# A change to a kernel

A Trainium2 kernel in raw Bass. Each change is traced through the code before it is run; then its result is given, and at the end why.

## The inputs

From the reference program:

~~~python
D_MODEL = 1024
BATCH = 1
SEQ = 256
DEPTH = 2
CHUNK = 64
Q_BLOCK = 128
ROPE_THETA = 500000.0
NORM_EPS = 1e-6
N_MIXERS = 2
DA_HEADS = 8
DA_HEAD_DIM = D_MODEL // (2 * DA_HEADS)
DA_ROT = DA_HEAD_DIM // 4
MLA_HEADS = 16
MLA_Q_RANK = 384
MLA_KV_RANK = 256
MLA_NOPE = 64
MLA_ROPE = 32
MLA_V = 64
FFN_HIDDEN = 2816
CONV_WIDTH = 3
N_DA_LAYERS = (DEPTH + N_MIXERS - 1) // N_MIXERS
N_MLA_LAYERS = DEPTH // N_MIXERS
N_CONV_LAYERS = (DEPTH + N_MIXERS - 1) // N_MIXERS
N_ATTN_LAYERS = DEPTH // N_MIXERS
N_HEADS = 16
N_KV_HEADS = 4
HEAD_DIM = D_MODEL // N_HEADS
GROUP = N_HEADS // N_KV_HEADS
WINDOW = 128
BLOCK = 128
NEG_INF = -1e30
N_BUCKETS = 32
MAX_DISTANCE = 128
PEER_HEADS = 8
N_KEYS = 128
N_EXPERTS = N_KEYS * N_KEYS
PEER_TOPK = 16
QUERY_DIM = 256
SUB_DIM = QUERY_DIM // 2
PEER_CHUNK = 128
RMS_EPS = 1e-6
_drawn_inputs = setup_inputs
def setup_inputs(seed=0):
    out = dict(first_inputs(seed))
    for name, value in second_inputs(seed + 1).items():
        if name != "x":
            out[name + "_2"] = value
    return out
def setup_inputs(seed=0):
    import zlib
    import numpy as np
    out = dict(_drawn_inputs(seed))
    spreads = {}
    factors = {'attn_norm_g': 2.85,
     'ffn_norm_g': 4.421,
     'da_subln_g': 4.836,
     'mla_q_norm_g': 8.0,
     'mla_kv_norm_g': 8.0,
     'ffn_conv_b': 4.578,
     'final_norm_g': 4.127,
     'attn_norm_g_2': 8.0,
     'attn_sink_2': 8.0,
     'rel_bias_2': 8.0,
     'ffn_norm_g_2': 8.0,
     'peer_w_q_2': 3.814,
     'peer_subkeys_2': 3.816,
     'peer_u_2': 4.225,
     'peer_v_2': 3.794,
     'final_norm_g_2': 2.879}
    for name, (base, spread) in spreads.items():
        noise = np.random.default_rng([zlib.crc32(name.encode()), seed]).standard_normal(out[name].shape)
        drawn = base * np.exp(spread * noise) if base else spread * noise
        out[name] = __import__('jax').numpy.asarray(drawn.astype(out[name].dtype))
    for name, factor in factors.items():
        out[name] = (out[name] * factor).astype(out[name].dtype)
    return out
~~~

## The kernel

This version passes the check below. Parts that the changes do not touch are left out, as marked.

~~~python
from contextlib import ExitStack
import numpy as np
import concourse.bass as bass
from concourse import mybir
ALU = mybir.AluOpType
ACT = mybir.ActivationFunctionType
AX = mybir.AxisListType
F32 = mybir.dt.float32
F32R = mybir.dt.float32r
U32 = mybir.dt.uint32
P = 128
T = 256
TT = T // P
D = 1024
KD = D // P
# ... lines 16 to 84 left out
IN_X = TT * D // T
def program(nc, I, consts, hot, laid_columns, laid_rows, out):
# ... lines 87 to 134 left out
    with ExitStack() as ctx:
# ... lines 136 to 147 left out
        X = sb("X", [P, TT, D])
# ... lines 149 to 172 left out
        aside = nc.dram_tensor("x_aside", [P, TT, D], F32, kind="Internal").ap()
        dtab = nc.dram_tensor("rel_bias_table", [GQA_H, 512], F32, kind="Internal").ap()
        def view(start, *dims):
            n = 1
            for d in dims:
                n *= d
            a = arena[:, start:start + n]
            if len(dims) == 1:
                return a
            names = "abcd"[:len(dims)]
            return a.rearrange("p (" + " ".join(names) + ") -> p " + " ".join(names),
                               **{k: d for k, d in zip(names[1:], dims[1:])})
# ... lines 185 to 200 left out
        def S(name):
            if name not in sems:
                sems[name] = ctx.enter_context(nc.semaphore(name))
            return sems[name]
# ... lines 205 to 211 left out
        XS = view(30720, TT, D)
# ... lines 213 to 217 left out
        fing = view(26000, D)
        lam_sum = small[:, 0:2]
        lamt = small[:, 240:248]
        neg_lam = small[:, 4:5]
        ss = small[:, 8:16]
        rstd = small[:, 16:24]
        sinks = small[:, 24:40]
        neg_sinks = small[:, 40:56]
        subg = small[:, 56:57]
        nmax = small[:, 64:96].rearrange("p (s t) -> p s t", t=TT)
        twice = small[:, 96:128].rearrange("p (s t) -> p s t", t=TT)
        den = small[:, 96:128]
        rden = small[:, 128:160].rearrange("p (s t) -> p s t", t=TT)
        sink_e = small[:, 160:192]
        sst = small[:, 192:208]
        rst = small[:, 208:224]
        rst_root = small[:, 64:80]
        minus1 = small[:, 6:7]
        class Att:
            pass
        da = Att()
        da.name, da.nsub, da.nheads, da.e = "da", 2 * DA_H, DA_H, 2 * DA_DH
        da.scale = DA_DH ** -0.5
        da.nqt, da.nkt, da.rows = DA_H, DA_H, P
        qkv = view(0, TT, 3 * D)
        da.qsrc = lambda t, j: qkv[:, t, j * P:(j + 1) * P]
        da.ksrc = lambda t, j: qkv[:, t, D + j * P:D + (j + 1) * P]
        vda = view(24576, TT, DA_H, 2 * DA_DH + 1)
        da.v = lambda t, h: vda[:, t, h, :]
        da.qT, da.kT = view(6144, DA_H, T), [view(8192, DA_H, T), view(10240, DA_H, T)]
        da.S, da.PT = view(12288, 16, 384), view(18432, 4, 384)
# ... lines 249 to 255 stand in the diff
        mla.scale = MLA_DQK ** -0.5
        mla.nqt, mla.nkt, mla.rows = MLA_H, MLA_H, MLA_DQK
        proj = view(0, TT, MLA_IN)
        mq = view(1344, TT, MLA_H, MLA_DQK)
        mv = view(26944, TT, MLA_H, MLA_V + 1)
        mk = view(6464, TT, MLA_H, MLA_DQK)
        mla.qsrc = lambda t, j: mq[:, t, j, :]
        mla.ksrc = lambda t, j: mk[:, t, j, :]
        mla.v = lambda t, h: mv[:, t, h, :]
# ... lines 265 to 271 stand in the diff
        mla.ktmp = view(23872 + 1100, 2, TT, MLA_ROPE // 2)
        gqa = Att()
        gqa.name, gqa.nsub, gqa.nheads, gqa.e = "gqa", GQA_H, GQA_H, GQA_DH
        gqa.scale = GQA_DH ** -0.5
        gqa.nqt, gqa.nkt, gqa.rows = GQA_H // 2, GQA_KV, P
        gqkv = view(0, TT, (GQA_H + 2 * GQA_KV) * GQA_DH)
        kdup = view(3072, TT, GQA_KV, 2, GQA_DH)
        gqa.qsrc = lambda t, j: gqkv[:, t, j * P:(j + 1) * P]
# ... lines 280 to 286 stand in the diff
        gqa.place = lambda s: (s // 2, s // 4, s % 2)
        gbias = view(15360, 3, GQA_H, P)
        for a in (da, mla, gqa):
            a.ring = a.PT.shape[1]
            a.need = (lambda s: s) if a is mla else (lambda s: s // 2)
        for a in (da, mla):
            a.segs = [(0, 0, P), (1, P, T)]
            a.blocks = [(0, 0, 0), (1, 0, P), (1, 1, T)]
        gqa.segs = [(0, 0, T), (1, T, T)]
        gqa.blocks = [(0, 0, 0), (0, 1, P), (1, 0, T), (1, 1, T + P)]
        def new_pairs(a, s):
            last = a.need(min(s + 2, a.nsub - 1))
            return range(0 if s == 0 else a.need(min(s + 1, a.nsub - 1)) + 1, last + 1)
        def sums_at(t, s):
            q = t * 16 + s
            return q // 7, (q % 7) * 65
        def sums_in(b):
            n = min(7, 2 * 16 - 7 * b)
            return 7 * b, n, PS[:, b, 0:n * 65].rearrange("p (q e) -> p q e", e=65)
        rq = view(0, 16, T)
        rsc = view(4096, TT, 16, P)
        rsc2 = view(8192, TT, 16, P)
        skT = view(14336, 16, P)
        sv = view(16384, TT, 16, TOPK)
        si = view(16896, TT, 16, TOPK)
        sif = view(17408, TT, 16, TOPK)
        cand = view(17920, TT, PH, CAND)
        cand2 = view(22016, TT, PH, CAND)
        tv = view(26112, TT, PH, TOPK)
        tp = view(26368, TT, PH, TOPK)
        tpf = view(26624, TT, PH, TOPK)
# ... lines 318 to 350 left out
        def _(pe):
# ... lines 352 to 487 left out
            def attention(a, groups):
# ... lines 489 to 498 left out
                def pair(j):
                    free = [(aq, j + 1)] + ([(ak, len(a.kT) * (j + 1))] if j < a.nkt else [])
                    b = aux((nm, "qk", j), free, bank())
                    for t in range(TT):
                        i = pe.transpose(PS[0:a.rows, b, t * P:(t + 1) * P], a.qsrc(t, j), ident)
                        o = PS[0:a.rows, b, T + t * P:T + (t + 1) * P]
                        if j < a.nkt and a is gqa:
# ... lines 506 to 509 left out
                def scores(s):
                    qt, kt, c2 = a.place(s)
                    b = aux((nm, "s", s), [(am, 2 * s + 2)], bank())
                    pe.wait_ge(aq, qt + 1)
                    pe.wait_ge(ak, len(a.kT) * (kt + 1))
                    for t, c, n in a.segs:
                        i = pe.matmul(PS[:, b, c:c + n], a.qT[0:a.rows, qt, t * P:(t + 1) * P], a.kT[c2][0:a.rows, kt, 0:n],
                                      start=True, stop=True)
                    i.then_inc(aux_full, 1)
                def turn_weights(s):
                    pe.wait_ge(aw, s + 1)
                    b = aux((nm, "p", s), [(ap, s + 1)], bank())
                    for n, (_, _, c) in enumerate(a.blocks):
                        i = pe.transpose(PS[:, b, n * P:(n + 1) * P], a.S[:, s, c:c + P], ident)
                    i.then_inc(aux_full, 1)
                def values(s):
                    pe.wait_ge(ap, s + 1)
                    h = s // 2 if a is da else s
                    if a is da and s % 2 == 0 and h >= 2:
                        pe.wait_ge(S("da_o_read"), 2 * (h - 1))
                    for t in range(TT):
                        ks = [(n, kt) for n, (qt, kt, _) in enumerate(a.blocks) if qt == t]
                        b, c = (2 * (h % 2) + t, (s % 2) * (a.e + 1)) if a is da else sums_at(t, s)
                        for n, kt in ks:
                            i = pe.matmul(PS[:, b, c:c + a.e + 1], a.PT[:, s % a.ring, n * P:(n + 1) * P], a.v(kt, h),
                                          start=(kt == 0), stop=(n == ks[-1][0]))
                    i.then_inc(av, 1)
                if a is gqa:
                    b = aux((nm, "v"), [(S("v_turned"), 1)], bank())
                    for t in range(TT):
# ... lines 540 to 553 stand in the diff
                            pe.wait_ge(S("v_turned"), 1)
# ... lines 555 to 562 stand in the diff
            def peer(layer):
                B, G0 = plan[f"peer{layer}"]
                a0 = layer * P
                h_summed, a_made = S("h_summed"), S("a_made")
                h0 = (P - LEAD) * layer - LEAD
                def hidden(i, ex=0, exa=0):
                    n = u_block(layer, i)
                    pe.wait_ge(lo_made, made(n) + ex)
                    if i >= LEAD + 2:
                        pe.wait_ge(h_summed, h0 + i - 1 + exa)
                    elif layer:
                        pe.wait_ge(h_summed, P - LEAD)
                    s = n % RING
                    for k in range(KD):
                        if i == LEAD and k % 2 == 0:
                            pe.wait_ge(S("x_low"), 4 * layer + k // 2 + 1)
                        w = slice(k * P, (k + 1) * P)
                        both = PS[:, 6 + i % 2, :].rearrange("p (c t) -> p c t", c=2)
                        pe.matmul(both, hi[:, s, w], xx[:, :, k, :], start=k == 0, stop=False)
                        m = pe.matmul(both[:, 0, :], lo[:, s, w], xh[:, k, :], start=False, stop=k == KD - 1)
                    m.then_inc(split_used, 1)
                def values(i, ex=0, exa=0):
                    n = v_block(layer, i)
                    pe.wait_ge(lo_made, made(n) + ex)
                    pe.wait_ge(a_made, a0 + i + 1 + exa)
                    s = n % RING
                    for t in range(TT):
                        for h in range(2):
                            ts = slice(t * P, (t + 1) * P)
                            w = slice(h * 512, (h + 1) * 512)
                            m = mm3(PS[:, 2 * ((G0 + h) % 2) + t, :], Ah[:, i % 2, ts], Al[:, i % 2, ts],
                                    hi[:, s, w], lo[:, s, w], i == 0, i == P - 1)
                            if i == P - 1 and not (t and h):
                                m.then_inc(part_summed, 1)
                    m.then_inc(split_used, 1)
# ... lines 598 to 601 left out
                for i in range(4):
                    values(i)
                with pe.Fori(0, (LEAD - 6) // 4, 1) as it:
                    for i in range(4, 8):
                        values(i, it * 4, it * 4)
                values(LEAD - 2)
                for i in (LEAD, LEAD + 1):
                    hidden(i)
                    values(i - 1)
                with pe.Fori(0, (P - LEAD - 2) // 4, 1) as it:
                    for i in range(LEAD + 2, LEAD + 6):
                        hidden(i, it * 8, it * 4)
                        values(i - 1, it * 8, it * 4)
                values(P - 1)
# ... lines 616 to 713 left out
            turn("oda", lambda t, k: da.O[:, t, k * P:(k + 1) * P])
# ... lines 715 to 750 left out
            attention(mla, (G0, G0 + 1))
            acc_free[G0 - 2] = acc_free[G0 - 1] = [(S("mla_o_read"), 5)]
            pe.wait_ge(S("mla_o_made2"), 2)
            turn("omla", lambda t, k: mla.O[:, t, k * P:(k + 1) * P])
# ... lines 755 to 765 left out
            for layer in range(2):
                if layer:
# ... lines 768 to 771 left out
                    attention(gqa, (G0, G0 + 1))
                    acc_free[G0 - 2] = acc_free[G0 - 1] = [(S("gqa_o_read"), 5)]
                    pe.wait_ge(S("gqa_o_made2"), 2)
                    turn("ogqa", lambda t, k: gqa.O[:, t, k * P:(k + 1) * P])
# ... lines 776 to 781 left out
        def _(act):
# ... lines 783 to 794 left out
            def turned(name, gain, first=0):
                base, kcs = xt[name]
                for k in range(kcs):
# ... lines 798 to 802 left out
                    cp.activation(xh[:, first + k, :], PS[:, b, (k % 2) * T:(k % 2 + 1) * T], ACT.Copy,
                                  scale=sc).then_inc(xt_hi, 1)
            def norm(name, gain=None):
                i, adds, j = norms[name]
                def scale(t):
                    act.wait_ge(S("rstd_made"), 2 * i + t + 1)
                    cp.activation(XS[:, t, 512:D], X[:, t, 512:D], ACT.Copy, scale=rstd[:, t:t + 1]).then_inc(xs_made, 1)
                def root(t):
                    act.wait_ge(ms_made, 2 * i + t + 1)
                    cp.activation(ss[:, 6 + t:7 + t], ss[:, 4 + t:5 + t], ACT.Sqrt).then_inc(rt_made, 1)
                whole = name not in ("f0", "f1") + BEHIND
                if not adds:
                    act.wait_ge(S("set_up"), 1)
                cp.activation(small[:, 58:59], ss[:, 4:5], ACT.Sqrt)
                for q, (t, w) in enumerate(quarters):
                    if adds:
                        act.wait_ge(x_new, adds - 3 + q)
                    elif q % 2 == 0:
                        act.wait_ge(S(f"x_in{t}"), 16)
                    cp.activation(XS[:, t, w], X[:, t, w], ACT.Square, scale=D ** -0.5,
                                  accum_out=ss[:, q:q + 1]).then_inc(sq_made, 1)
                    if q == (2 if name in ("n6", "f1") else 1):
                        root(0)
                    if q == 2 and whole:
                        scale(0)
                if name in BEHIND:
                    turned(name, gain)
                    root(1)
                    return
                root(1)
                if whole:
                    scale(1)
                if gain is not None:
                    turned(name, gain)
            def rows_copy(name, g, G0, size, dst, bank_ex=0, ex=0):
                cp.copy(dst(0), PS[:, 2 * (G0 % 2), 0:size]).then_inc(S("copied_act"), 1)
            def attention(a):
                nm = a.name
# ... lines 841 to 850 stand in the diff
                        cp.activation(a.S[:, s, c:c + w], a.S[:, s, c:c + w], ACT.Tanh, scale=-1.0,
                                      bias=nmax[:, s, t:t + 1]).then_inc(S(f"{nm}_tanh_made"), 1)
                def probs(s):
                    act.wait_ge(aux_full, aux_at[(nm, "p", s)])
                    if s >= a.ring:
                        act.wait_ge(S(f"{nm}_values_made"), s - a.ring + 1)
                    cp.activation(a.PT[:, s % a.ring, 0:w_all], PS[:, aux_bank[(nm, "p", s)], 0:w_all], ACT.Square,
                                  scale=0.5, bias=minus1).then_inc(S(f"{nm}_pT_made"), 1)
                if a is gqa:
                    act.wait_ge(aux_full, aux_at[(nm, "v")])
# ... lines 861 to 867 stand in the diff
                            act.wait_ge(S(f"{nm}_kT_made"), len(a.kT) * (j + 1))
                        cp.activation(a.qT[0:a.rows, j, :], PS[0:a.rows, aux_bank[(nm, "qk", j)], 0:T], ACT.Copy,
# ... lines 870 to 881 stand in the diff
                                          accum_out=sst[:, t * DA_H + h:t * DA_H + h + 1]).then_inc(S("da_sq_made"), 1)
                    if a is gqa and s == a.nsub:
                        act.wait_ge(S("sink_diff"), 1)
                        cp.activation(sink_e, sink_e, ACT.Tanh).then_inc(S("sink_tanh"), 1)
                    if a is gqa and s == a.nsub + 1:
                        act.wait_ge(S("sink_recip"), 1)
                        cp.activation(sink_e, sink_e, ACT.Square, scale=2.0, bias=minus1).then_inc(S("sink_exp"), 1)
                splits_to(plan[f"{nm}_wo"][0] + AHEAD)
                if a is da:
                    act.wait_ge(S("da_ms_made"), 1)
                    cp.activation(rst_root, sst, ACT.Sqrt).then_inc(S("da_rt_made"), 1)
            def after(B):
                act.wait_ge(split_used, B)
            def load(dst, src):
                act.dma_start(dst, src).then_inc(params_in, 16)
            load(con[:, P:], consts[:, P:])
            load(lamv, laid_rows[:, 0:4 * DA_DH].rearrange("o (k d) -> o k d", d=DA_DH).to_broadcast([P, 4, DA_DH]))
            load(sinks, laid_rows[:, 4 * DA_DH:].to_broadcast([P, GQA_H]))
            load(subg, I["da_subln_g"].rearrange("l (p o) -> p (l o)", o=1))
            load(hotv[0:BUCKETS + 1, :], hot[:, 0:512])
            load(relv[0:BUCKETS, :], I["rel_bias_2"])
            load(relv[BUCKETS:BUCKETS + 1, :], hot[BUCKETS:BUCKETS + 1, 512:])
            act.wait_ge(S("columns_in"), 16)
            norm("n0", G_ATTN)
            splits_to(1)
            act.wait_ge(S("rstd_made"), 1)
            B, G0 = plan["da_qkv"]
            def qkv_copy(g, it=0):
                ex = it * 2
                act.wait_ge(split_used, B + 4 * g + 4 + ex * 4)
                src = PS[:, 2 * ((G0 + g) % 2), :]
                if g >= 4:
                    cp.activation(vda[:, 0, 4 * g - 16:4 * g - 12, 0:2 * DA_DH],
                                  src.rearrange("p (h e) -> p h e", e=2 * DA_DH), ACT.Copy,
                                  scale=rstd[:, 0:1]).then_inc(S("copied_act"), 1)
                else:
                    cp.activation(qkv[:, 0, bass.ds(g * 512 + ex * 512, 512)], src, ACT.Copy,
                                  scale=rstd[:, 0:1]).then_inc(S("copied_act"), 1)
# ... lines 920 to 936 left out
            def ffn(layer, nm, gain):
# ... lines 938 to 941 left out
                def conv_a(g, it=0):
                    act.wait_ge(split_used, B + 4 * g + 4 + it * 8)
                    for n in range(4):
                        col = (2 * g + n if n < 2 else FT + 2 * g + n - 2) + it * 4
                        cp.activation(cbuf[:, g % 2, n, :], PS[:, 2 * ((G0 + g) % 2) + n // 2, (n % 2) * T:(n % 2 + 1) * T],
                                      ACT.Identity, scale=pT[:, bass.ds(W + 4 * FT + col, 1)],
                                      bias=pT[:, bass.ds(W + 6 * FT + col, 1)]).then_inc(S("conv_a"), 1)
                def silu(g, it=0):
                    act.wait_ge(S("conv_made"), 4 * (base + g) + 4 + it * 8)
                    cp.activation(sil[:, g % 2, :], cbuf[:, g % 2, 0:2, :].rearrange("p a b -> p (a b)"),
                                  ACT.Tanh, scale=0.5).then_inc(S("silu_made"), 1)
# ... lines 953 to 976 left out
            def rows_linear(name, groups, dst, after=(), normed=None):
# ... lines 978 to 984 left out
                def copy(g):
# ... lines 986 to 990 left out
                    else:
                        act.wait_ge(S("rstd_made"), 2 * norms[normed][0] + 1)
                        cp.activation(o, ps, ACT.Copy, scale=rstd[:, 0:1]).then_inc(S("copied_act"), 1)
# ... lines 994 to 1001 left out
            def squares(x, c0, c1):
                act.wait_ge(S("copied_dve"), copies + x + 1)
                act.wait_ge(S("copied_act"), copies + x + 1)
                for t in range(TT):
                    cp.activation(XS[:, t, c0:c1], proj[:, t, c0:c1], ACT.Square,
# ... lines 1007 to 1030 left out
            attention(mla)
# ... lines 1032 to 1038 left out
            for g in range(6):
# ... lines 1040 to 1045 left out
                elif g < 4:
                    act.wait_ge(S("mix_u"), g - 1)
                    for k in range(4 * (g - 2), 4 * (g - 1)):
                        cp.activation(cvZ[:, k, :], cvU[:, k, :], ACT.Copy,
                                      scale=pT[:, W_CONV2 + KD + k:W_CONV2 + KD + k + 1]).then_inc(S("mix_z"), 1)
# ... lines 1051 to 1055 left out
            def routing(layer):
# ... lines 1057 to 1082 left out
                cp.activation(tv, tv, ACT.Tanh, scale=0.25).then_inc(S("weights_tanh"), 1)
# ... lines 1084 to 1086 left out
                cp.activation(tv, tv, ACT.Square, scale=2.0, bias=minus1).then_inc(S("weights_exp"), 1)
# ... lines 1088 to 1145 left out
            attention(gqa)
# ... lines 1147 to 1153 left out
            for n, (t, w) in enumerate(((0, slice(0, D)),) + tuple(quarters[2:])):
# ... lines 1155 to 1158 left out
        def _(dve):
# ... lines 1160 to 1176 left out
            def rsqrt(ms, root, out, tmp):
# ... lines 1178 to 1180 left out
                return V.scalar_tensor_tensor(out, tmp, 1.5, out, ALU.add, ALU.mult)
            def exp_small(x, n, ni, r, p):
                link(V.tensor_scalar(x, x, -87.0, 88.0, ALU.max, ALU.min))
                link(V.tensor_scalar(n, x, 1.0 / float(np.log(2.0)), 12582912.0, ALU.mult, ALU.add))
                link(V.tensor_scalar(n, n, 12582912.0, None, ALU.subtract))
                link(V.scalar_tensor_tensor(r, n, -0.693359375, x, ALU.mult, ALU.add))
                link(V.scalar_tensor_tensor(r, n, 2.12194440054690583e-4, r, ALU.mult, ALU.add))
# ... lines 1188 to 1191 left out
                for k in range(7, 0, -1):
                    link(V.scalar_tensor_tensor(p, p, terms[k], r, ALU.add, ALU.mult))
                link(V.tensor_scalar(p, p, 1.0, None, ALU.add))
                link(V.tensor_scalar(n, n, 127.0, None, ALU.add))
# ... lines 1196 to 1216 left out
            def mean(name, t):
                i, adds, j = norms[name]
                dve.wait_ge(sq_made, 4 * i + 2 * t + 2)
                V.tensor_scalar(ss[:, 4 + t:5 + t], ss[:, 2 * t:2 * t + 1], ss[:, 2 * t + 1:2 * t + 2], EPS, ALU.add,
                                ALU.add).then_inc(ms_made, 1)
# ... lines 1222 to 1225 left out
            def scaled(name, t):
                i, adds, j = norms[name]
                dve.wait_ge(S("rstd_made"), 2 * i + t + 1)
                if name in ("f0", "f1"):
                    dve.wait_ge(S("gain_in"), 16 if name == "f0" else 32)
                    to, made = (X, x_new) if name == "f0" else (XS, S("final_made"))
                    for w in ((slice(0, 512), slice(512, D)) if t else (slice(0, D),)):
# ... lines 1233 to 1243 left out
            def add_x(name, B_end, then, gain):
# ... lines 1245 to 1247 left out
                for q, (t, w) in enumerate(quarters):
# ... lines 1249 to 1255 left out
                    V.tensor_tensor(X[:, t, w], X[:, t, w], PS[:, 2 * ((G0 + q % 2) % 2) + t, :], ALU.add).then_inc(x_new, 1)
# ... lines 1257 to 1268 left out
                scaled(then, 1)
                if gain is not None:
                    turned(then, gain)
            def wide(name, n, then, gain):
                splits_to(plan[name][0] + n + 2)
                add_x(name, plan[name][0] + n, then, gain)
            def rope(x1, x2, cos, sin, t1, t2, o1=None, o2=None):
                last([V.tensor_tensor(t1, x1, sin, ALU.mult), V.tensor_tensor(t2, x2, sin, ALU.mult)])
                o1, o2 = (x1 if o1 is None else o1), (x2 if o2 is None else o2)
                last([V.tensor_tensor(o1, x1, cos, ALU.mult), V.tensor_tensor(o2, x2, cos, ALU.mult)])
                last([V.tensor_tensor(o1, o1, t2, ALU.subtract), V.tensor_tensor(o2, o2, t1, ALU.add)])
            def clear_keys(a):
                v = vda if a is da else vback
                last([V.memset(a.kT[0][P // 2:P, :, :], 0.0), V.memset(a.kT[1][0:P // 2, :, :], 0.0),
                      V.memset(v[:, :, :, a.e:a.e + 1], 1.0)])
            def attention(a):
                nm = a.name
                cols = a.segs[-1][1] + a.segs[-1][2]
                def largest(s):
                    dve.wait_ge(aux_full, aux_at[(nm, "s", s)])
                    b = aux_bank[(nm, "s", s)]
                    if a is gqa and s % 4 == 0:
                        dve.wait_ge(S(f"bias_in{s // 4}"), 48)
                    for t, c, w in a.segs:
                        extra = gbias[:, 1 - t:3 - t, s, :] if a is gqa else mask[:, 2 * P - w:2 * P].unsqueeze(1)
                        k = w // P if a is gqa else 1
                        V.tensor_tensor_reduce(a.S[:, s, c:c + w].rearrange("p (k n) -> p k n", k=k),
                                               PS[:, b, c:c + w].rearrange("p (k n) -> p k n", k=k), extra, -1.0,
                                               neg_sinks[:, s:s + 1] if a is gqa else 3.0e38, ALU.add, ALU.min,
                                               nmax[:, s, t:t + 1]).then_inc(S(f"{nm}_max_made"), 1)
                def begin(s):
# ... lines 1300 to 1310 stand in the diff
                    o = PS[:, b:b + 2, 0:2 * (a.e + 1)].rearrange("p t (c e) -> p t c e", c=2)
                    link(V.reciprocal(rden[:, 2 * h:2 * h + 2, :].rearrange("p c t -> p t c"), o[:, :, :, a.e]))
                    link(V.tensor_scalar(rden[:, 2 * h + 1, :], rden[:, 2 * h + 1, :], neg_lam, None, ALU.mult))
                    last([V.tensor_scalar(da.otmp[:, t, :], o[:, t, 0, 0:a.e], rden[:, 2 * h, t:t + 1], None, ALU.mult) for t in range(TT)])
# ... lines 1315 to 1321 stand in the diff
                            n = a.rows // len(a.kT)
# ... lines 1323 to 1336 stand in the diff
                                    ALU.add).then_inc(S("sink_diff"), 1)
                    dve.wait_ge(S("sink_tanh"), 1)
                    link(V.tensor_scalar(sink_e, sink_e, -1.0, 1.0, ALU.mult, ALU.add))
                    V.reciprocal(sink_e, sink_e).then_inc(S("sink_recip"), 1)
                oview = a.O.rearrange("p t (h e) -> p t h e", e=a.e)
                if a is da:
                    dve.wait_ge(S("da_sq_made"), 2 * DA_H)
                    V.tensor_scalar(sst, sst, 1.0 / (2 * DA_DH), EPS, ALU.mult, ALU.add).then_inc(S("da_ms_made"), 1)
                    dve.wait_ge(S("da_rt_made"), 1)
                    link(rsqrt(sst, rst_root, rst, small[:, 240:256]))
                    for t in range(TT):
                        r = rst[:, t * DA_H:(t + 1) * DA_H].unsqueeze(2).to_broadcast([P, DA_H, a.e])
                        V.tensor_tensor(oview[:, t], oview[:, t], r, ALU.mult).then_inc(S("da_o_made2"), 1)
                    splits_to(plan["da_wo"][0] + 1)
                    return
                dve.wait_ge(S(f"{nm}_values_made"), a.nsub)
                parts = [sums_in(b) for b in range(5)]
                inv = rden.rearrange("p s t -> p (s t)")
                if a is gqa:
                    dve.wait_ge(S("sink_exp"), 1)
                    last([V.tensor_tensor(den[:, q:q + n], o[:, :, a.e], sink_e[:, q:q + n], ALU.add) for q, n, o in parts])
                    link(V.reciprocal(inv, den))
                else:
                    last([V.reciprocal(inv[:, q:q + n], o[:, :, a.e]) for q, n, o in parts])
                for q, n, o in parts:
                    cuts = [q] + [x for x in (16,) if q < x < q + n] + [q + n]
                    for x0, x1 in zip(cuts, cuts[1:]):
                        i = V.tensor_tensor(oview[:, x0 // 16, x0 % 16:x0 % 16 + x1 - x0, :], o[:, x0 - q:x1 - q, 0:a.e],
                                            inv[:, x0:x1].unsqueeze(2).to_broadcast([P, x1 - x0, a.e]), ALU.mult)
                    i.then_inc(S(f"{nm}_o_read"), 1)
# ... lines 1367 to 1393 left out
            link(V.tensor_reduce(lam_sum, lamp, AX.X, ALU.add))
# ... lines 1395 to 1399 left out
            link(V.tensor_scalar(neg_lam, neg_lam, -LAMBDA_INIT, None, ALU.add))
            splits_to(4)
            heads = qkv[:, :, 0:2 * D].rearrange("p t (x g d) -> p t x g d", x=2, d=DA_DH)
# ... lines 1403 to 1427 left out
            def ffn(layer):
# ... lines 1429 to 1431 left out
                def conv(g, back, it=0):
                    tap = 2 - back
                    dve.wait_ge(S("conv_a") if back == 1 else S("conv_b"), 4 * (base + g) + 4 + it * 8)
                    for n in range(4):
# ... lines 1436 to 1438 left out
                        i = V.scalar_tensor_tensor(c, u, pT[:, bass.ds(W + tap * 2 * FT + col, 1)], c, ALU.mult, ALU.add)
                        i.then_inc(S("conv_b") if back == 1 else S("conv_made"), 1)
                def prod_out(g, it=0):
# ... lines 1442 to 1444 left out
                    V.scalar_tensor_tensor(sil[:, g % 2, :], sil[:, g % 2, :], 1.0, gate, ALU.add, ALU.mult).then_inc(S("gate_made"), 1)
# ... lines 1446 to 1496 left out
            def scaled_part(x, c0, c1):
                m = slice(2 * x, 2 * x + 2)
                dve.wait_ge(S("mla_sq"), 2 * x + 2)
                V.tensor_scalar(sst[:, m], sst[:, m], 1.0 / (c1 - c0), EPS, ALU.mult, ALU.add).then_inc(S("mla_ms"), 1)
# ... lines 1501 to 1518 left out
            for t in range(TT):
                cos = con[:, C_MCOS + t * R:C_MCOS + (t + 1) * R]
                sin = con[:, C_MSIN + t * R:C_MSIN + (t + 1) * R]
                rope(proj[:, t, c0:c0 + R], proj[:, t, c0 + R:c0 + 2 * R], cos, sin, mla.ktmp[:, 0, t], mla.ktmp[:, 1, t],
                     mla.kpe[:, t, 0:R], mla.kpe[:, t, R:2 * R])
            for t in range(TT):
                link(V.tensor_copy(mk[:, t, :, MLA_NOPE:MLA_DQK], mla.kpe[:, t, :].unsqueeze(1).to_broadcast([P, MLA_H, MLA_ROPE])))
# ... lines 1526 to 1531 left out
            def rope_q(t):
# ... lines 1533 to 1536 left out
                rope(mq[:, t, :, MLA_NOPE:MLA_NOPE + R], mq[:, t, :, MLA_NOPE + R:MLA_DQK], cos, sin,
                     mla.tmp[:, 0, t], mla.tmp[:, 1, t])
# ... lines 1539 to 1552 left out
            attention(mla)
# ... lines 1554 to 1559 left out
            for g in range(6):
# ... lines 1561 to 1565 left out
                if g in (2, 3):
# ... lines 1567 to 1574 left out
                    last([V.scalar_tensor_tensor(cvZ[:, k, 1:T], cvU[:, k, 0:T - 1], pT[:, W_CONV2 + k:W_CONV2 + k + 1],
                                                 cvZ[:, k, 1:T], ALU.mult, ALU.add) for k in ks])
                    last([V.scalar_tensor_tensor(cvZ[:, k, 0:T - 1], cvU[:, k, 1:T], pT[:, W_CONV2 + 2 * KD + k:W_CONV2 + 2 * KD + k + 1],
                                                 cvZ[:, k, 0:T - 1], ALU.mult, ALU.add) for k in ks])
# ... lines 1579 to 1587 left out
            def routing(layer):
# ... lines 1589 to 1617 left out
                for t in range(TT):
                    halves = sv[:, t].rearrange("p (h c) k -> p h c k", c=2)
                    n = WHOLE * TOPK
                    for lo_a, hi_a, nb, c0 in ((0, WHOLE, TOPK, 0), (WHOLE, TOPK, CUT, n)):
                        na = hi_a - lo_a
                        dst = cand[:, t, :, c0:c0 + na * nb].rearrange("p h (a b) -> p h a b", a=na)
                        ins = V.tensor_tensor(dst, halves[:, :, 0, lo_a:hi_a].unsqueeze(3).to_broadcast([P, PH, na, nb]),
                                              halves[:, :, 1, 0:nb].unsqueeze(2).to_broadcast([P, PH, na, nb]), ALU.add)
# ... lines 1626 to 1636 left out
                for r, step_p, first in ((ra, TOPK, 0), (rb, CUT, WHOLE * TOPK - WHOLE * CUT)):
                    link(V.tensor_scalar(r, tpf, 1.0 / step_p, -first / step_p - (step_p - 1) / (2.0 * step_p), ALU.mult, ALU.add))
                    link(V.tensor_scalar(r, r, whole, None, ALU.add))
                    link(V.tensor_scalar(r, r, whole, None, ALU.subtract))
                link(V.tensor_tensor(ra, ra, rb, ALU.max))
                link(V.tensor_scalar(rows_end[:, 0], ra, float(CUT), float(WHOLE * TOPK - WHOLE * CUT), ALU.mult, ALU.add))
# ... lines 1643 to 1646 left out
                for c in range(2):
# ... lines 1648 to 1654 left out
                    V.tensor_reduce(sel[:, c].rearrange("p t k -> p (t k)"), seltmp[c].rearrange("p g k m -> p (g k) m"),
                                    AX.X, ALU.add).then_inc(S("sel_made"), 1)
                    dve.wait_ge(S("sel_made"), 3 * layer + c + 1)
                dve.wait_ge(S("weights_tanh"), layer + 1)
                link(V.tensor_scalar(tv, tv, -1.0, 1.0, ALU.mult, ALU.add))
# ... lines 1660 to 1662 left out
                last([V.tensor_reduce(wsum, tv, AX.X, ALU.add)])
# ... lines 1664 to 1691 left out
            def peer(layer):
# ... lines 1693 to 1715 left out
                def add_parts(i, ex=0):
                    dve.wait_ge(split_used, u_block(layer, i) + 1 + 2 * ex)
                    dve.wait_ge(S("a_made"), P * layer + i - 1 + ex)
                    V.tensor_reduce(gl[:, i % 2, :], PS[:, 6 + i % 2, :].rearrange("p (c t) -> p t c", c=2), AX.X,
                                    ALU.add).then_inc(S("h_summed"), 1)
# ... lines 1721 to 1725 left out
                        add_parts(LEAD + x, it * 2)
                        split(M + p0 + 2 * x, BLK, it * 4)
                        split(M + p0 + 2 * x + 1, BLK, it * 4)
                add_parts(P - 2)
                split(B + 2 * P - 1)
                add_parts(P - 1)
                nxt[0] = B + 2 * P
                if layer == 0:
                    splits_to(B + 2 * P + 2)
                add_x(f"peer{layer}", B + 2 * P, *(("f1", None) if layer else ("n6", G_ATTN2)))
            routing(0)
            peer(0)
            clear_keys(gqa)
            rows_linear("gqa_qkv", [([2] * 4, 512, 0)] * 3, lambda t, g: gqkv[:, t, g * 512:(g + 1) * 512], (), "n6")
            dve.wait_ge(S("copied_act"), tcopies["gqa_qkv"] + 3)
            dve.wait_ge(S("copied_dve"), tcopies["gqa_qkv"] + 3)
            last([V.tensor_copy(kdup[:, t], gqkv[:, t, D:D + GQA_KV * GQA_DH].rearrange("p (g d) -> p g d", d=GQA_DH)
                                .unsqueeze(2).to_broadcast([P, GQA_KV, 2, GQA_DH])) for t in range(TT)])
            V.tensor_copy(small[:, 5:6], neg_lam).then_inc(S("gqa_rows_ready"), 1)
            attention(gqa)
            turned("ogqa", None)
            wide("gqa_wo", 8, "n7", G_FFN2 + KD)
            routing(1)
            peer(1)
        @block.gpsimd
        def _(pool):
            def attention(a):
                cols = a.segs[-1][1] + a.segs[-1][2]
                def double(s):
                    pool.wait_ge(S(f"{a.name}_max_made"), 2 * s + 2)
# ... lines 1756 to 1762 stand in the diff
                    if s + 1 < a.nsub:
                        double(s + 1)
                    plus_one(s)
            attention(da)
            attention(mla)
            for layer in range(2):
                if layer:
                    attention(gqa)
                a0 = layer * P
                pool.wait_ge(split_used, plan[f"wq{layer}"][0] + 16)
                for n in range(4):
                    w = slice(2 * n, 2 * n + 2)
                    nc.gpsimd.tensor_tensor(xw[:, w, :], xl[:, w, :].bitcast(F32), xh[:, w, :].bitcast(F32),
                                            ALU.add).then_inc(S("x_whole"), 1)
                pool.wait_ge(S("places_made"), layer + 1)
                st = seltmp[1]
                for m in range(DVE_KEYS, TOPK):
                    nc.gpsimd.tensor_scalar(st[:, :, :, m], tijf[:, 1].rearrange("p t h k -> p (t h) k"), float(m), None,
                                            ALU.is_equal).then_inc(S("keys_compared"), 1)
                pool.wait_ge(S("keys_compared"), (TOPK - DVE_KEYS) * (layer + 1))
                keys = sif.rearrange("p t (h c) k -> p (t h) c k", c=2)[:, :, 1, DVE_KEYS:]
                nc.gpsimd.tensor_tensor(st[:, :, :, DVE_KEYS:], st[:, :, :, DVE_KEYS:],
                                        keys.unsqueeze(2).to_broadcast([P, TT * PH, TOPK, TOPK - DVE_KEYS]),
                                        ALU.mult).then_inc(S("keys_picked"), 1)
                def lead_low(i, ex=0):
                    pool.wait_ge(S("lead_high"), LEAD * layer + i + 1 + ex)
                    if i >= 2:
                        pool.wait_ge(split_used, v_block(layer, i - 2) + 1 + ex)
                    g = G[:, bass.ds(i + ex, 1), :].rearrange("p a b -> p (a b)")
                    nc.gpsimd.tensor_tensor(Al[:, i % 2, :], g, Ah[:, i % 2, :].bitcast(F32), ALU.subtract).then_inc(S("a_made"), 1)
# ... lines 1793 to 1812 left out
        def _(sp):
# ... lines 1814 to 1855 left out
            def even(name, w, groups, cols=None):
                B = plan[name][0]
                w = tiles(w)
                for g in range(groups):
                    c = 512 * (g if cols is None else cols[g])
# ... lines 1861 to 1883 left out
            sp.dma_start(fing, I["final_norm_g"].unsqueeze(0).to_broadcast([P, D])).then_inc(S("gain_in"), 16)
# ... lines 1885 to 1923 left out
            sp.dma_start(fing, I["final_norm_g_2"].unsqueeze(0).to_broadcast([P, D])).then_inc(S("gain_in"), 16)
# ... lines 1925 to 1933 left out
def kernel(**inputs):
# ... lines 1935 to 1937 left out
    arrays, I = {}, {}
    for name in _INS:
# ... lines 1940 to 1942 left out
        if name == "peer_u_2":
            a = a.reshape(2, P, P, KD, P).transpose(0, 1, 4, 3, 2).reshape(2, P * P, D)
# ... lines 1945 to 1948 left out
        I[name] = nc.dram_tensor("in_" + name, a.shape, mybir.dt.from_np(a.dtype), kind="ExternalInput").ap()
# ... lines 1950 to 1961 left out
    out = nc.dram_tensor("out", (1, T, D), F32, kind="ExternalOutput").ap()
# ... lines 1963 to 1965 left out
~~~

## The check

Each version is built for the chip and then run in the instruction-level simulator with its race detector on. The run must end, and the outputs must be finite and agree with the reference within bounds. A version can fail by a data race, a semaphore race, a deadlock, NaN or inf, wrong values, a read of memory that it has not written, or a refusal by the build. The simulator fills memory that was never written with NaN and refuses most reads of bytes that still belong to an earlier tile. The race detector takes semaphore waits and drains, with what follows from them, as order. Queue order serves between TensorE's matmuls and transposes, except in the row-tile case below; on another engine it does not order a compute instruction's write after an earlier compute instruction's read, whatever the distance. It also counts as data races, when nothing orders them, two engines on one PSUM bank and 32-partition quadrant, reads included; two matmuls from different row tiles of one tiling mode into one bank and quadrant; and two Pool instructions in which different Q7 cores both read or both write the same 16 partitions, the cores being counted from each operand's start partition. A wait on an engine's compute instruction covers its earlier compute instructions. Most reads of SBUF or PSUM bytes last written under another tensor's name are refused, padding included.

## Change 1, to the kernel above

~~~diff
--- before.py
+++ after.py
@@ -249,7 +249,7 @@
         da.O = qkv[:, :, 0:D]
         da.place = lambda s: (s // 2, s // 2, s % 2)
         da.sq = view(19968, TT, D)
-        da.hb, da.otmp = view(22528, 4, 384), view(24064, TT, P)
+        da.hb, da.otmp = view(21504, 5, 384), view(24064, TT, P)
         da.tmp = view(21504, 2, TT, 32, DA_ROT // 2)
         mla = Att()
         mla.name, mla.nsub, mla.nheads, mla.e = "mla", MLA_H, MLA_H, MLA_V
@@ -265,7 +265,7 @@
         mla.qT, mla.kT = view(9536, MLA_H, T), [view(13632, MLA_H, T)]
         mla.S, mla.PT = view(17728, 16, 384), view(23872, 8, 384)
         mla.O = view(1344, TT, D)
-        mla.hb = view(30016, 4, 384)
+        mla.hb = view(30016, 5, 384)
         mla.place = lambda s: (s, s, 0)
         mla.tmp = view(23872, 2, TT, MLA_H, MLA_ROPE // 2)
         mla.kpe = view(23872 + 1024, TT, MLA_ROPE)
@@ -280,7 +280,7 @@
         gqa.ksrc = lambda t, j: kdup[:, t, j, :, :].rearrange("p c d -> p (c d)")
         vback = view(27648, TT, GQA_KV, GQA_DH + 1)
         gqa.v = lambda t, h: vback[:, t, h // 4, :]
-        gqa.hb = view(25600, 4, 512)
+        gqa.hb = view(29200, 5, 512)
         gqa.qT, gqa.kT = view(4096, 8, T), [view(6144, 4, T), view(28176, 4, T)]
         gqa.S, gqa.PT = view(7168, 16, 512), view(23552, 4, 512)
         gqa.O = gqkv[:, :, 0:D]
@@ -540,14 +540,14 @@
                         i = pe.matmul(PS[:, b, t * T:(t + 1) * T], anti,
                                       gqkv[:, t, (GQA_H + GQA_KV) * GQA_DH:(GQA_H + 2 * GQA_KV) * GQA_DH], start=True, stop=True)
                     i.then_inc(aux_full, 1)
-                for s in range(a.nsub + 6):
+                for s in range(a.nsub + 7):
                     for j in new_pairs(a, s) if s < a.nsub else ():
                         pair(j)
                     if s < a.nsub:
                         scores(s)
-                    if 0 <= s - 4 < a.nsub:
-                        turn_weights(s - 4)
-                    if s == 6:
+                    if 0 <= s - 5 < a.nsub:
+                        turn_weights(s - 5)
+                    if s == 7:
                         for g in groups:
                             acc_ready(g)
                         if a is gqa:
@@ -555,8 +555,8 @@
                         if a is da:
                             pe.wait_ge(S("copied_act"), 6)
                             pe.wait_ge(S("copied_dve"), 6)
-                    if s >= 6:
-                        values(s - 6)
+                    if s >= 7:
+                        values(s - 7)
                 ao = S(f"{nm}_o_read")
                 acc_free[groups[-1]] = acc_free[groups[-1] - 1] = [(ao, 2 * DA_H if a is da else 5)]
                 bank_free[4] = [(ao, 2 * DA_H if a is da else 5)]
@@ -841,10 +841,10 @@
                 w_all = P * len(a.blocks)
                 def soft(s):
                     act.wait_ge(S(f"{nm}_twice_made"), s + 1)
-                    if s >= 4:
-                        act.wait_ge(S(f"{nm}_w_made"), s - 3)
+                    if s >= 5:
+                        act.wait_ge(S(f"{nm}_w_made"), s - 4)
                     for t, c, w in a.segs:
-                        cp.activation(a.hb[:, s % 4, c:c + w], a.S[:, s, c:c + w], ACT.Exp, scale=-2.0,
+                        cp.activation(a.hb[:, s % 5, c:c + w], a.S[:, s, c:c + w], ACT.Exp, scale=-2.0,
                                       bias=twice[:, s, t:t + 1]).then_inc(S(f"{nm}_guess_made"), 1)
                     act.wait_ge(S(f"{nm}_guess_made"), 2 * s + 2)
                     for t, c, w in a.segs:
@@ -861,7 +861,7 @@
                     cp.copy(vback[:, :, :, 0:GQA_DH],
                             PS[:, aux_bank[(nm, "v")], :].rearrange("p (t g d) -> p t g d", t=TT, d=GQA_DH)).then_inc(S("v_turned"), 1)
                 cp.activation(small[:, 58:59], ss[:, 4:5], ACT.Exp, scale=0.0)
-                for s in range(a.nsub + (9 if a is da else 5)):
+                for s in range(a.nsub + (11 if a is da else 6)):
                     for j in new_pairs(a, s) if s < a.nsub else ():
                         act.wait_ge(aux_full, aux_at[(nm, "qk", j)])
                         if j < a.nkt:
@@ -870,12 +870,12 @@
                                       scale=a.scale / 4).then_inc(S(f"{nm}_qT_made"), 1)
                     if s < a.nsub:
                         soft(s)
-                    if 0 <= s - 4 < a.nsub:
-                        probs(s - 4)
-                    if a is da and s == a.nsub + 4:
+                    if 0 <= s - 5 < a.nsub:
+                        probs(s - 5)
+                    if a is da and s == a.nsub + 5:
                         cp.activation(small[:, 58:59], ss[:, 4:5], ACT.Sqrt)
-                    if a is da and s % 2 == 1 and 0 <= s - 9 < a.nsub:
-                        h = (s - 9) // 2
+                    if a is da and s % 2 == 0 and 0 <= s - 10 < a.nsub:
+                        h = (s - 10) // 2
                         act.wait_ge(S("da_o_read"), 2 * h + 2)
                         for t in range(TT):
                             cp.activation(da.sq[:, t, h * a.e:(h + 1) * a.e], da.O[:, t, h * a.e:(h + 1) * a.e], ACT.Square,
@@ -1300,11 +1300,11 @@
                     dve.wait_ge(S(f"{nm}_tanh_made"), 2 * s + 2)
                     dve.wait_ge(S(f"{nm}_comp_made"), s + 1)
                     e = a.S[:, s, 0:cols]
-                    V.scalar_tensor_tensor(e, e, -1.0, a.hb[:, s % 4, 0:cols], ALU.add, ALU.mult).then_inc(S(f"{nm}_newton"), 1)
+                    V.scalar_tensor_tensor(e, e, -1.0, a.hb[:, s % 5, 0:cols], ALU.add, ALU.mult).then_inc(S(f"{nm}_newton"), 1)
                 def finish(s):
                     dve.wait_ge(S(f"{nm}_newton"), s + 1)
                     e = a.S[:, s, 0:cols]
-                    V.scalar_tensor_tensor(e, e, 4.0, a.hb[:, s % 4, 0:cols], ALU.add, ALU.mult).then_inc(S(f"{nm}_w_made"), 1)
+                    V.scalar_tensor_tensor(e, e, 4.0, a.hb[:, s % 5, 0:cols], ALU.add, ALU.mult).then_inc(S(f"{nm}_w_made"), 1)
                 def head_out(h):
                     dve.wait_ge(S("da_values_made"), 2 * h + 2)
                     b = 2 * (h % 2)
@@ -1315,7 +1315,7 @@
                     for t in range(TT):
                         V.scalar_tensor_tensor(da.O[:, t, h * a.e:(h + 1) * a.e], o[:, t, 1, 0:a.e], rden[:, 2 * h + 1, t:t + 1],
                                                da.otmp[:, t, :], ALU.mult, ALU.add).then_inc(S("da_o_read"), 1)
-                for s in range(a.nsub + (7 if a is da else 3)):
+                for s in range(a.nsub + (8 if a is da else 4)):
                     for j in new_pairs(a, s) if s < a.nsub else ():
                         if j < a.nkt:
                             dve.wait_ge(aux_full, aux_at[(nm, "qk", j)])
@@ -1323,14 +1323,14 @@
                             for c in range(len(a.kT)):
                                 V.tensor_copy(a.kT[c][c * n:(c + 1) * n, j, :],
                                               PS[c * n:(c + 1) * n, aux_bank[(nm, "qk", j)], T:2 * T]).then_inc(S(f"{nm}_kT_made"), 1)
-                    if 0 <= s - 3 < a.nsub:
-                        begin(s - 3)
+                    if 0 <= s - 4 < a.nsub:
+                        begin(s - 4)
                     if s < a.nsub:
                         largest(s)
-                    if 0 <= s - 3 < a.nsub:
-                        finish(s - 3)
-                    if a is da and s % 2 == 0 and s >= 8:
-                        head_out((s - 8) // 2)
+                    if 0 <= s - 4 < a.nsub:
+                        finish(s - 4)
+                    if a is da and s % 2 == 1 and s >= 9:
+                        head_out((s - 9) // 2)
                 if a is gqa:
                     dve.wait_ge(S("gqa_max_made"), 2 * GQA_H)
                     V.tensor_tensor(sink_e.rearrange("p (t s) -> p s t", t=TT), nmax, sinks.unsqueeze(2).to_broadcast([P, GQA_H, TT]),
@@ -1756,7 +1756,7 @@
                     nc.gpsimd.tensor_scalar(twice[:, s, :], nmax[:, s, :], 2.0, None, ALU.mult).then_inc(S(f"{a.name}_twice_made"), 1)
                 def plus_one(s):
                     pool.wait_ge(S(f"{a.name}_guess_made"), 2 * s + 2)
-                    h = a.hb[:, s % 4, 0:cols]
+                    h = a.hb[:, s % 5, 0:cols]
                     nc.gpsimd.tensor_scalar(h, h, 1.0, None, ALU.add).then_inc(S(f"{a.name}_comp_made"), 1)
                 double(0)
                 for s in range(a.nsub):
~~~

### Trace

1. The hunks in order.
- da.hb moves from `view(22528, 4, 384)` to `view(21504, 5, 384)`. Otmp stays at 24064, and the neighbouring lines name da.sq at 19968 and da.tmp at 21504.
- mla.hb grows from 4 to 5 slots at 30016.
- gqa.hb moves from 25600 to 29200, with 5 slots of 512.
- PE: turn_weights lags by 5 and values by 7. The loop runs nsub+7 trips, and the accumulator wait sits at s == 7.
- ACT soft: the guard is s >= 5 on w_made s-4, and the slot is s % 5.
- ACT loop: nsub+11 or nsub+6 trips, probs(s-5), Sqrt at nsub+5, and the da squares on even s with h=(s-10)//2.
- DVE: begin and finish use slot s % 5 and lag by 4. head_out comes on odd s >= 9, in nsub+8 or nsub+4 trips.
- Pool plus_one: slot s % 5.

2. Where does the new da.hb lie? It has 5*384 = 1920 elements, so 21504..23424. Slot 0 is 21504..21888, slot 1 is 21888..22272, and slot 4 ends at 23424, below otmp at 24064. Da.S is 12288..18432 and da.PT is 18432..19968, both clear. Da.tmp has 2*2*32*8 = 1024 elements (DA_ROT is 16), so 21504..22528, and it now shares bytes with slots 0 to 2. Da.sq has 2*1024 elements, so 19968..22016, and it now shares 21504..22016 with slots 0 and 1. The old hb began at 22528 and touched neither.

3. Da.tmp first: can ACT's first Exp overwrite rope scratch still in use? The calls that use it in the da rope are left out. `rope` runs on DVE, and soft(0) waits for da_twice_made 1. Pool's double(0) gives that after `pool.wait_ge(S(f"{a.name}_max_made"), 2 * s + 2)`, which `largest(0)` raises on DVE within attention. The check counts a wait on an engine's compute instruction as covering its earlier compute instructions, so rope work that precedes attention on DVE is ordered before the Exp.

4. The slot rotation: is slot s % 5 free when soft(s) writes it? soft(5) writes slot 0 after w_made 1, which is finish(0), the last reader of slot 0. soft(10) waits for w_made 6, which is finish(5). soft(15) waits for w_made 11, which is finish(10). Finish(s) follows newton s+1, which follows comp_made s+1, so Pool's write is covered as well. For soft(5), DVE reaches finish(0) in trip 4 and needs only tanh 2 and comp 1 for it. The rotation itself holds.

5. Do the loops reach their ends?
- DVE: begin(15) and finish(15) are at s = 19. head_out(7) is at s = 23, the last trip of nsub+8.
- PE: turn_weights(15) is at s = 20 and values(15) at s = 22, the last trip.
- ACT: probs(15) is at s = 20, Sqrt at 21, and squares for h = 7 at s = 24, inside 27 trips.
- The mla and gqa ACT loops end at s = 21, which holds both probs(15) and the sink step at s = 17.

6. Can the new lags lock up? head_out(0) at DVE trip 9 wants da_values_made 2, which is values(1) at PE trip 8. That trip also turns weights 3, finished at DVE trip 7. values(4) at PE trip 11 wants da_o_read 2, which is head_out(0) at DVE trip 9. probs(4) at ACT trip 9 wants values_made 1, given at PE trip 7. On gqa, ACT at s = 16 waits for sink_diff. DVE needs tanh 32 (ACT trip 15) and largest(15) (PE trip 15) for it, both earlier. The body of `aux` is left out, so bank reuse is not fully visible. No cycle appears in the printed lines.

7. Now da.sq against da.hb. The ACT write is `da.sq[:, t, h * a.e:(h + 1) * a.e]` with a.e = 128. For t = 1 the row starts at 19968+1024 = 20992. For h = 3 the write covers 21376..21504, just below hb. For h = 4 it covers 21504..21632, the first 128 columns of hb slot 0. Heads 5 and 6 cover 21632..21888, also slot 0. Head 7 covers 21888..22016, in slot 1.

8. When is head 4 squared, and who still needs slot 0? It comes at ACT trip s = 18, since (18-10)//2 = 4. Slot 0 is held last by s = 15, because 15 % 5 = 0. Its readers are `V.scalar_tensor_tensor(e, e, -1.0, a.hb[:, s % 5, 0:cols], ...)` in begin(15) and the like line in finish(15), both at DVE trip 19. Pool's plus_one(15) reads and writes it too.

9. What holds the Square back? Its own wait is `act.wait_ge(S("da_o_read"), 2 * h + 2)`, so 10. head_out(4) meets it at DVE trip 17, after finish(13) and before begin(14). Before it in ACT trip 18, probs(13) waits for aux_full of turn_weights(13), which needs w_made 14, again finish(13). Its ring wait is values_made 10. Nothing on ACT by then waits for w_made 16 or newton 16.

10. Could the reverse order exist, with begin(15) before the Square? begin(15) waits for tanh_made 32, raised in ACT trip 15, and comp_made 16. Neither increment follows the Square of trip 18. DVE's head_out(5), at trip 19 after finish(15), is awaited only by ACT trip 20. So the t = 1 write for h = 4 and the DVE reads of slot 0 are unordered both ways. Pool's comp for s = 15 is likewise uncovered, since finish(13) implies only comp_made 14.

11. Do heads 5 to 7 add to it? Head 5's square waits for da_o_read 12, which is head_out(5), issued after finish(15). Slot 0 is then released. Heads 6 and 7 come later still. Slot 1 was last held by s = 11. The overlap in question is head 4 alone.

12. Mla.hb: 30016+1920 = 31936, inside the reach of XS (30720..32768). Mv ends at 26944+2080 = 29024, below hb. The old four slots already reached 31552, so no new tensor is entered. The later norm's XS writes follow x additions that depend on the attention output.

13. Gqa.hb: 29200+2560 = 31760. kT[1] is 28176..29200 and vback ends at 27648+520 = 28168, so both only touch or clear it. It now shares XS from 30720. The XS contents are n6's Square outputs, kept only for their accumulator and written before the qkv product that precedes scores and hence the first Exp. The turning lines are partly left out, but n6's result passes through the PE transposes.

14. Weighing. The rotation, trip counts and lags are consistent. The first fault met is in the da attention: ACT's Square for head 4, row t = 1, writes 21504..21632 with no order against Pool's plus_one(15) and DVE's begin(15) and finish(15) on hb slot 0. Missing order is present on every schedule. Wrong weights for s = 15 would follow only where the Square lands early. The expected report is a data race in SBUF.

Verdict before the run: it fails with a data race (chance of passing: 3 in 100).

### Result

The version failed with a data race.

~~~text
RaceCondition: Single-core race (core 0)
WRITE(arena_49) without proper synchronization with prior op WRITE(arena_49) which is Pool instruction #37, but this WRITE is only synchronized with Pool instructions through #35.
Prior Instruction I-14558 :  PL TensorScalarPtr wait:S[da_guess_made]>=32 out=[dt.float32@arena_49_set+21504:[[32768, 128], [1, 384]]] in=[dt.float32@arena_49_set+21504:[[32768, 128], [1, 384]], 1] op0=AluOpType.add reverse0=False op1=AluOpType.bypass reverse1=False apply_transpose=False is_tensor_scalar_addr=False is_scalar_tensor_tensor=False is_tensor_tensor_scan=False negate_second_output=False  update:S[da_comp_made]++1
Current Instruction I-8195 : ACT Activation out=[dt.float32@arena_49_set+21504:[[32768, 128], [1, 128]], dt.float32@small_65_set+204:[[256, 128], [1, 1]]] in=[dt.float32@arena_49_set+3584:[[32768, 128], [1, 128]], 0, 1, 0] func=ActivationFunctionType.Square  update:S[da_sq_made]++1
~~~

## Trying a fix

Step 10 found this fault. Prior is Pool #37, `plus_one(15)` at `da_guess_made` 32; current is ACT's head 4 Square over 21504..21632, covered only through Pool #35. The new start 21504 set it off; `da.hb` must clear `da.sq`, which ends at 22016, and `da.otmp` at 24064.

~~~diff
--- before.py
+++ after.py
@@ -250,5 +250,5 @@
         da.place = lambda s: (s // 2, s // 2, s % 2)
         da.sq = view(19968, TT, D)
-        da.hb, da.otmp = view(21504, 5, 384), view(24064, TT, P)
+        da.hb, da.otmp = view(22016, 5, 384), view(24064, TT, P)
         da.tmp = view(21504, 2, TT, 32, DA_ROT // 2)
         mla = Att()
~~~

Five slots take 1920 elements, 22016..23936, so no Square can touch them and `da.otmp` stays clear. `da.tmp` still shares 22016..22528, but its rope work on DVE likely precedes `largest(0)`, which the first Exp follows through `double(0)`. The failing placement shared even more of it. The remaining risk is later: the new `gqa.hb` at 29200 and the extra `mla.hb` slot may meet views in left-out lines. All lags and counts stay as traced, so passing is likely. Chance of passing: 85 in 100.

The patched version passed the check.

The run confirms that five slots at 22016..23936 pass, ending the overlap with `da.sq`; the patched version was not run on a chip. The patch cures the fault and adds no wait. It gives up none of the slots or lags; only the start of `da.hb` differs from the change. The forecast's "likely precedes" rested on left-out rope calls, and no run tested the `mla.hb` or `gqa.hb` hunk alone.

## Why change 1 failed

The deciding rule is the check's: waits and drains, with what follows from them, give order between engines, and the order in which two engines happen to reach their instructions does not. In the passing kernel no order was needed, because `da.hb` began at 22528, past the end of `da.sq`.

The Trainium skill's architecture overview calls unsynchronised access to the same memory by independent engines a real hazard. A chip could lose the guess for s = 15 if the Square landed early; that was not run.

The trace in hindsight. The verdict before the run was right, and for the reported cause. Steps 7 to 10 decided it.

Step 4 is false in "needs only tanh 2 and comp 1 for it": in DVE trip 4 `largest(s)` stands between begin(0) and finish(0), so scores(4) must also have been made. No cycle follows. Step 10 is too narrow in "awaited only by ACT trip 20": PE's values(14), at PE trip 21, also waits for da_o_read 12. That wait puts nothing before the Square of trip 18, so the conclusion stands.

Step 3 rested on left-out rope calls, step 6 on the unseen body of `aux`, and step 13 partly on left-out turning lines. The patched version keeps the lags, the trip counts and the `mla.hb` and `gqa.hb` hunks, places `da.hb` at 22016, and passed. In the simulator those doubts close for it, the remaining overlap of `da.hb` with `da.tmp` included.

To carry over. When a scratch buffer is moved or enlarged inside a shared arena, add up the end of every neighbouring view, including outputs kept only for their accumulator. For each overlap, find a wait or a drain that, with what follows from it, covers the last user of the exact slot.
